# A change to a kernel

A Trainium2 kernel in raw Bass. Each change is traced through the code before it is run; then its result is given, and at the end why.

## The inputs

From the reference program:

~~~python
D_MODEL = 1024
BATCH = 1
SEQ = 512
DEPTH = 1
HEAD_DIM = D_MODEL // 16
RET_HEADS = 8
NSA_HEADS = 8
NSA_KV_GROUPS = 2
HEADS_PER_GROUP = NSA_HEADS // NSA_KV_GROUPS
RET_WIDTH = RET_HEADS * HEAD_DIM
NSA_WIDTH = NSA_HEADS * HEAD_DIM
MIX_WIDTH = RET_WIDTH + NSA_WIDTH
KV_WIDTH = NSA_KV_GROUPS * HEAD_DIM
RET_CHUNK = 128
RET_ROPE_BASE = 10000.0
NSA_ROPE_BASE = 500000.0
ROPE_DIM = HEAD_DIM // 4
CMP_BLOCK = 32
CMP_STRIDE = 16
CMP_HIDDEN = 256
SLC_BLOCK = 64
SLC_TOPK = 16
WINDOW = 512
NSA_QBLK = 64
NEG = -1e30
BIG = 1e9
EPS = 1e-6
SPLITS = (RET_WIDTH, RET_WIDTH, RET_WIDTH, RET_WIDTH, NSA_WIDTH, 6 * KV_WIDTH, 3 * NSA_HEADS, NSA_WIDTH)
PROJ_WIDTH = sum(SPLITS)
CHUNK = 64
HEAD_DIM_2 = 64
H_SB = 8
H_CH = 8
W_SB = H_SB * HEAD_DIM_2
W_CH = H_CH * HEAD_DIM_2
MIX_WIDTH_2 = W_SB + W_CH
LOOKBACK = 8
BAND = (LOOKBACK + 1) * CHUNK
REL_CLIP = 128
Q_BLOCK = 128
D_FF = 2816
PLE_DIM = 256
NEG_INF = -1e30
_drawn_inputs = setup_inputs
def setup_inputs(seed=0):
    out = dict(first_inputs(seed))
    for name, value in second_inputs(seed + 1).items():
        if name != "x":
            out[name + "_2"] = value
    return out
def setup_inputs(seed=0):
    import zlib
    import numpy as np
    out = dict(_drawn_inputs(seed))
    spreads = {}
    factors = {'g_post': 2.729,
     'cmp_pe_k': 8.0,
     'cmp_w1_k': 2.773,
     'cmp_w2_k': 2.838,
     'cmp_pe_v': 4.865,
     'rel_bias_2': 8.0,
     'g_ffn2_pre_2': 2.855,
     'g_ffn2_post_2': 4.161}
    for name, (base, spread) in spreads.items():
        noise = np.random.default_rng([zlib.crc32(name.encode()), seed]).standard_normal(out[name].shape)
        drawn = base * np.exp(spread * noise) if base else spread * noise
        out[name] = __import__('jax').numpy.asarray(drawn.astype(out[name].dtype))
    for name, factor in factors.items():
        out[name] = (out[name] * factor).astype(out[name].dtype)
    return out
~~~

## The kernel

This version passes the check below. Parts that the changes do not touch are left out, as marked.

~~~python
from contextlib import ExitStack
import numpy as np
import concourse.bass as bass
from concourse import mybir
P = 128
SEQ = 512
DM = 1024
KT = DM // P
TT = SEQ // P
HD = 64
NH = 8
FF = 2816
# ... lines 13 to 47 left out
def build(nc, a):
    with ExitStack() as ctx:
# ... lines 50 to 191 left out
        def wait(eng, s, value):
            if value > 0:
                eng.wait_ge(*((s.sem, s.base + value) if isinstance(s, Event) else (s, value)))
# ... lines 195 to 229 left out
        E = {n: Event(n) for n in (
            "silu_c converted ada_dot gain_cols x_sq angle sines x_stats u_t u_hi u_lo "
            "y_copy y_sq y_sum y_st y_ln y_rstd y_t x_new nu_hi nu_lo n_sq n_sum n_st n_ln n_rstd half "
# ... lines 233 to 413 left out
                E["n_sum"].mark(nc.gpsimd.tensor_tensor(T[4][:, h], T[2][:, h] if k == 1 else T[4][:, h],
                                                        T[2 + k % 2][:, h], ALU.add))
# ... lines 416 to 494 left out
        def _(act):
# ... lines 496 to 525 left out
            def n_rms(t):
                wait(act, E["n_st"], 2 * t + 2)
                E["n_ln"].mark(f(T[6][:, cols_of(t)], B[5][:, cols_of(t)], ACT.Ln, scale=1.0 / DM, bias=EPS))
                wait(act, E["n_ln"], t + 1)
                E["n_rstd"].mark(f(T[6][:, cols_of(t)], T[6][:, cols_of(t)], ACT.Exp, scale=-0.5))
# ... lines 531 to 652 left out
                    if 3 <= m < N + 3:
                        for s in range(2):
                            u = 2 * (m - 3) + s
                            i = units[u]["i"]
                            wait(act, tag["tr"], u + 1)
                            wait(act, tag["pv"], u - 3)
                            tag["hi"].mark(f(AH2[:, u % 4, 0:(i + 1) * P], PT_BANK[s][:, 0:(i + 1) * P], ACT.Copy))
                    if m < N:
                        for s in range(2):
                            u = 2 * m + s
                            L, S = units[u]["L"], S_RING[u % 8]
                            wait(act, tag["max"], u + 1)
                            if units[u]["bias"] is None:
                                wait(act, tag["tr"], u - 7)
                                src, scale = S_BANK[u % 4], 1.0
                            else:
                                src, scale = S, -1.0
                            tag["exp"].mark(f(S[:, 0:L], src[:, 0:L], ACT.Exp, scale=scale,
                                              bias=NMAX[:, u % 8:u % 8 + 1], accum_out=SUMS[:, u % 8:u % 8 + 1]))
            def nsa_ahead(m):
                if m == 0:
                    gn_std(2)
                    gn_x(3)
                if m == 1:
                    gn_sq(3)
                if m == 2:
                    for g in range(2):
                        wait(act, E["cmp_st"], g + 1)
                        E["cmp_sc"].mark(f(SCT[:, g, :], B[g][:, :], ACT.Copy))
                    gn_hi(2)
                if m == 3:
                    gn_std(3)
                if m == 5:
                    gn_hi(3)
                if m == 6:
                    wait(act, E["cmp_sub"], 1)
                    E["cmp_exp"].mark(f(SCB[:, :, :, :], SCB[:, :, :, :], ACT.Exp))
                if m in (10, 11):
                    wait(act, E["cmp_t"], m - 9)
                    E["cmp_tc"].mark(f(PTC[:, m - 10, :], PT_BANK[m - 10][:, :], ACT.Copy))
                if m >= 12 and (m - 12) % 8 == 0:
                    j = (m - 12) // 8
                    for s in range(2):
                        wait(act, NSA["pv"], 16 * j + 15 + s)
                        wait(act, at_lo, (j // 2) * (1 + s))
                        at_x.mark(f(T[10 + s][pair_rows(j), :], B[s][0:HD, :], ACT.Copy))
                if m in (21, 37):
                    for s in range(2):
                        wait(act, at_m, 2 * (m // 37) + s + 1)
                        at_hi.mark(f(UH[:, 4 + m // 37 + 2 * s, :], T[10 + s][:, :], ACT.Copy))
                if m == 37:
                    hi_of_weights(D_P2 + 4)
                    hi_of_weights(D_P2 + 5)
                if m in (29, 31):
                    hi_of_weights(D_P2 + (m - 29) // 2)
                if m == 35:
                    hi_of_weights(D_P2 + 2)
                    hi_of_weights(D_P2 + 3)
            softmax_pairs(NSA_UNITS, NSA, nsa_ahead)
            def project_out(phase, d0, t, scale, up):
                table_set(EXP_LN_SET)
                for m in range(8):
                    if m + 6 < 8:
                        hi_of_weights(d0 + m + 6)
                    wait(act, E["half"], 4 * t + m + 1)
                    y_out(t, m, B[uses[phase, m][0]], Y_H)
                    if phase == "p2" and 3 <= m < 7:
                        hi_of_weights(up + m - 3)
                y_rms(t)
                for m in range(8):
                    act.wait_ge(mm, d0 + m + 1)
                    if phase == "p6" and m == 0:
                        hi_of_weights(up)
                        hi_of_weights(up + 1)
                    elif phase == "p6" and m < 3:
                        hi_of_weights(up + m + 1)
                    y_out(t + 1, m, B[uses[phase, 8 + m][0]], Y_H)
                    for k in ((), (), (0,), (1, 2), (3, 4), (5,), (6,), (7,))[m]:
                        next_hi(t, k, scale)
                y_rms(t + 1)
# ... lines 733 to 740 stand in the diff
                    if j >= 2:
                        hi_of_weights(d0 + j + 2)
                    if j % 2 == 0:
                        act.wait_ge(f_g, n0 + j // 2 + 1)
                        f(T[2 + j // 2][:, :], T[j // 2][:, :], ACT.Silu).then_inc(f_s, 1)
                    else:
                        act.wait_ge(f_h, n0 + j // 2 + 1)
                        f(HH[:, j // 2, :], T[5][:, :], ACT.Copy).then_inc(f_hh, 1)
                c4 = d0 // 4
                with act.Fori(1, 11) as i:
                    for j in range(4):
                        nxt = (j + 2) % 4
                        act.wait_ge(raw_here[nxt], i * 16 + 16 * (c4 + 1 + (j >= 2)))
                        f(WH[:, nxt, :], RAW[:, nxt, :], ACT.Copy).then_inc(w_hi, 1)
                        if j % 2 == 0:
                            act.wait_ge(f_g, i * 2 + (n0 + j // 2 + 1))
                            f(T[2 + j // 2][:, :], T[j // 2][:, :], ACT.Silu).then_inc(f_s, 1)
                        else:
                            act.wait_ge(f_h, i * 2 + (n0 + j // 2 + 1))
                            f(HH[:, i * 2 + j // 2, :], T[5][:, :], ACT.Copy).then_inc(f_hh, 1)
            def mlp_down(d0, t, scale):
                table_set(EXP_LN_SET)
                for c in range(16):
                    hi_of_weights(d0 + c + 2)
                    if scale is None and c == 8:
                        act.wait_ge(ple_here, 16)
                        E["pt_hi"].mark(f(PTH[:, :, :], PLT[:, :, :], ACT.Copy))
                for m in range(8):
                    if m + 2 < 8:
                        hi_of_weights(d0 + 16 + m + 2)
                    wait(act, E["half"], 4 * t + m + 1)
                    y_out(t, m, B[DOWN_BANK[m]], Y_U)
                hi_of_weights(d0 + 24)
                hi_of_weights(d0 + 25)
                for n, m in enumerate(SECOND_HALF):
                    act.wait_ge(mm, d0 + 16 + n + 1)
                    y_out(t + 1, n, B[DOWN_BANK[m]], Y_U, m)
                    if scale is not None and n < 2:
                        hi_of_weights(d0 + 26 + n)
                    if n == 0:
                        y_rms(t)
                    for k in ((), (), (0,), (1, 2), (3,), (4,), (5,), (6, 7))[n]:
                        next_hi(t, k, scale)
                    if scale is None and n in (2, 4):
                        hi_of_weights(D_PG + n // 2 - 1)
            project_out("p2", D_P2, 0, VECS[:, V_F1PRE:V_F1PRE + 8], D_F1)
            mlp_up(D_F1, 0, 1, VECS[:, V_F1PRE:V_F1PRE + 8])
            mlp_down(D_D1, 2, VECS[:, V_MPRE:V_MPRE + 8])
# ... lines 789 to 796 stand in the diff
                wait(act, E["sb_m"], u + 1)
                chain.done(f(z, z, ACT.Exp))
                E["sb_l"].mark(f(z, z, ACT.Ln, bias=1.0))
            def sb_weights(u):
                L = sb_len(u)
                wait(act, E["sb_zz"], u + 1)
                wait(act, E["sb_lo"], u - 3)
                E["sb_p"].mark(f(P_RING[u % 4][:, 0:L], sb_bank(u)[:, 0:L], ACT.Exp))
            def sb_weights_hi(u):
                L = sb_len(u)
                wait(act, E["sb_pm"], u + 1)
                wait(act, E["sb_pv"], u - 3)
                E["sb_hi"].mark(f(AHS[:, u % 4, 0:L], P_RING[u % 4][:, 0:L], ACT.Copy))
            for c in range(8):
                if c >= 2:
                    hi_of_weights(D_P5 + c + 2)
                if c == 7:
                    hi_of_weights(D_P5 + 10)
                wait(act, E["p5_q"], c + 1)
                E["p5_hi"].mark(f(P5_HI[c], T[c % 2][:, :], ACT.Copy))
            hi_of_weights(D_P5 + 11)
            def head_out(tag, h, Y, done, count):
                p = h // 2
                wait(act, done, count)
                tag["y"].mark(f(Y[pair_rows(h), p, :], B[h % 2][0:HD, :], ACT.Copy))
                if h % 2 == 1:
                    wait(act, tag["y"], h + 1)
                    if tag is SBN:
                        wait(act, tag["sum"], p - 1)
                    tag["sq"].mark(f(SQA[:, SQ_SLOT[tag["y"]][p], :], Y[:, p, :], ACT.Square))
            def heads_rstd(tag, bank, tile):
                wait(act, tag["st"], 2)
                tag["ln"].mark(f(tile[:, :], bank[:, :], ACT.Ln, scale=1.0 / SEQ, bias=EPS))
                wait(act, tag["ln"], 1)
                tag["std"].mark(f(tile[:, :], tile[:, :], ACT.Exp, scale=-0.5))
            def heads_hi(tag, p, tiles, MH):
                wait(act, tag["m"], p + 1)
                tag["hi"].mark(f(MH[:, p, :], tiles[p % 2][:, :], ACT.Copy))
            def stick_breaking(n):
                for v, (due, t, bank, (VH, VL), closes) in enumerate(V_TILES):
                    if due == n:
                        if closes:
                            act.wait_ge(mm, D_P5 + 12 if v < 4 else D_P6)
                        else:
                            wait(act, vb_done, v + 1 - v // 4)
                        E["p5_vhi"].mark(f(VH[:, t, :], B[bank][:, :], ACT.Copy, scale=RT[:, t:t + 1]))
                if n >= 11 and n % 8 in (3, 4):
                    head_out(SBN, 2 * ((n - 11) // 8) + n % 8 - 3, YA, E["sb_pv"], n - 4)
                if 0 <= n - 3 < 32:
                    sb_weights_hi(n - 3)
                if n < 32:
                    sb_exp_log(n)
                if 0 <= n - 2 < 32:
                    sb_weights(n - 2)
                if n in P5_EVICT:
                    wait(act, E["p5_q"], P5_EVICT[n] + 1)
                    E["p5_hi"].mark(f(P5_HI[P5_EVICT[n]], T[P5_EVICT[n] % 2][:, :], ACT.Copy))
                if n in P5_SPLIT:
                    hi_of_weights(D_P5 + P5_SPLIT[n])
            table_set(EXP_LN_SET)
            act.wait_ge(x_saved, 32)
            for n in range(32):
                stick_breaking(n)
            def band_ahead(m):
                if m < 5:
                    stick_breaking(32 + m)
                if m == 6:
                    heads_rstd(SBN, B[7], T[11])
                if m in (9, 11, 13, 15):
                    heads_hi(SBN, (m - 9) // 2, T[2:4], MAH)
                if m >= 8 and m % 4 == 0:
                    p = (m - 8) // 4
                    for s in range(2):
                        head_out(BDN, 2 * p + s, YB, BAND["pv"], 8 * p + 7 + s)
                if m == 16:
                    hi_of_weights(D_P6)
                if m == 19:
                    hi_of_weights(D_P6 + 1)
                    hi_of_weights(D_P6 + 2)
            softmax_pairs(BAND_UNITS, BAND, band_ahead)
# ... lines 877 to 1318 left out
                    sb_weights_lo(n - 3)
                if 0 <= n - 1 < 32:
                    sb_soft_lo(n - 1)
                if n - 1 in P5_EVICT:
                    i = P5_EVICT[n - 1]
                    wait(dve, E["p5_hi"], i + 1)
                    E["p5_lo"].mark(tt(P5_LO[i], T[i % 2][:, :], P5_HI[i], ALU.subtract))
                if n - 1 in P5_SPLIT:
                    lo_of_weights(D_P5 + P5_SPLIT[n - 1])
                if n < 32:
                    sb_soft(n)
            for n in range(32):
                stick_breaking(n)
            def heads_scaled(tag, p, Y, gain, tile, tiles):
                wait(dve, tag["lo"], p - 1)
                tag["m"].mark(stt(tiles[p % 2][:, :], Y[:, p, :], VEC2[:, gain + p:gain + p + 1], tile[:, :], ALU.mult, ALU.mult))
            def heads_lo(tag, p, tiles, MH, ML):
                wait(dve, tag["hi"], p + 1)
                tag["lo"].mark(tt(ML[:, p, :], tiles[p % 2][:, :], MH[:, p, :], ALU.subtract))
            def band_ahead(m):
                if m < 4:
                    stick_breaking(32 + m)
                if m in (8, 10, 12, 14):
                    wait(dve, SBN["std"], 1)
                    heads_scaled(SBN, (m - 8) // 2, YA, V2_SB, T[11], T[2:4])
                if m in (9, 11, 13, 15):
                    heads_lo(SBN, (m - 9) // 2, T[2:4], MAH, MAL)
                if m == 17:
                    lo_of_weights(D_P6)
                if m == 19:
                    lo_of_weights(D_P6 + 1)
                    lo_of_weights(D_P6 + 2)
            softmax_pairs(BAND_UNITS, BAND, band_ahead)
            for m in range(3, 6):
                lo_of_weights(D_P6 + m)
            wait(dve, BDN["std"], 1)
            for p in range(5):
                if p < 4:
                    heads_scaled(BDN, p, YB, V2_BAND, T[10], T[4:6])
                if p >= 1:
                    heads_lo(BDN, p - 1, T[4:6], MBH, MBL)
            project_out(D_P6, 4, VECS[:, V_MPOST:V_MPOST + 8], VEC2[:, V2_F2PRE:V2_F2PRE + 8], D_F2)
            mlp_up(D_F2, 22)
            chain.done(ts(SC[:, :], VEC2[:, V2_F2POST:V2_F2POST + 8], 0.5, None, ALU.mult))
            mlp_down(D_D2, 6, SC, None)
            wait(dve, E["y_rstd"], 8)
            for n in range(KT + 2):
                next_u(7, n, Y_U, SC, None)
                if n in (6, 9):
                    lo_of_weights(D_PG + n // 3)
            PLE_GAIN = VEC2[:, V2_PLE:V2_PLE + 8]
            for n in range(16):
                m, h = n % 8, cols_of(n // 8)
                wait(dve, E["pl_s"], n + 1)
                pl_y.mark(tt(YE[:, m, h], EP[:, m, h], T[m % 2][:, h], ALU.mult))
                if n < 4:
                    lo_of_weights(D_PG + 4 + n)
                if n == 9:
                    wait(dve, E["y_rstd"], 9)
                if 10 <= n < 16:
                    next_u(8, n - 10, YE, PLE_GAIN, None, last_stage=True)
            for n in range(6, KT + 1):
                next_u(8, n, YE, PLE_GAIN, None, last_stage=True)
            wait(dve, E["y_rstd"], 10)
            for n in range(KT + 1):
                next_u(9, n, YE, PLE_GAIN, None, last_stage=True)
        @block.tensor
        def _(pe):
            mat = nc.tensor.matmul
            def stats(k, bank):
                wait(pe, E["x_sq"], k + 1)
                E["x_stats"].mark(mat(bank[:, :], ONES, SQ[:, k % 4, :], start=(k == 0), stop=(k == KT - 1)))
            def y_stats(t):
                h = cols_of(t)
                wait(pe, E["y_sum"], 6 * t + 6)
                if t in (3, 7):
                    wait(pe, E["y_copy"], 8 * t + 8)
                E["y_st"].mark(mat(B[4][:, h], ONES, T[7][:, h], start=True, stop=False))
                wait(pe, E["y_sq"], 8 * t + KT)
                E["y_st"].mark(mat(B[4][:, h], ONES, T[9][:, h], start=False, stop=True))
            def n_stats(t):
                h, c = cols_of(t), t
                wait(pe, E["n_sum"], 6 * c + 6)
                E["n_st"].mark(mat(B[5][:, h], ONES, T[4][:, h], start=True, stop=False))
                wait(pe, E["n_sq"], 8 * c + KT)
                E["n_st"].mark(mat(B[5][:, h], ONES, T[3][:, h], start=False, stop=True))
            def keep_clock(n, operand, bank):
                for _ in range(n):
                    mat(bank[:, :], operand[:, 0:P], operand, start=True, stop=True)
            def wtile(W, d, n, width=P):
                return W[:, d % SLOTS, n * width:(n + 1) * width]
            def bank_of(phase, n):
                bank, freed = uses[phase, n]
                if freed is not None:
                    wait(pe, *freed)
                return B[bank]
            def feature_chunk(d, out, uh, ul):
                pe.wait_ge(w_lo, d + 1)
                for k in range(KT):
                    ins = mm3(out[:, :], wtile(WH, d, k), wtile(WL, d, k), uh(k), ul(k), k == 0, k == KT - 1)
                ins.then_inc(mm, 1)
            def first_chunks():
                pe.wait_ge(w_lo, 1)
                keep_clock(12, KEPT[KEPT_AT["p1"][0]][0][:, 0:SEQ], B[4])
                for k, d in FIRST_STEPS:
                    wait(pe, E["u_lo"], k + 1)
                    pe.wait_ge(w_lo, d + 1)
                    hi, lo = kept_weights("p1", d) if d < 4 else (WH[:, d % SLOTS, :], WL[:, d % SLOTS, :])
                    ks = slice(k * P, (k + 1) * P)
                    ins = mm3((bank_of("p1", d) if k == 0 else B[d])[:, :], hi[:, ks], lo[:, ks], UH[:, k, :], UL[:, k, :],
                              k == 0, k == KT - 1)
                    if k == KT - 1:
                        ins.then_inc(mm, 1)
            def half_chunk(d, out, uh, ul, t, done, ready=None, between=None, tiles=range(KT)):
                h = cols_of(t)
                hi, lo = kept_weights(*PHASE_OF[d]) if d in PHASE_OF else (WH[:, d % SLOTS, :], WL[:, d % SLOTS, :])
                pe.wait_ge(w_lo, d + 1)
                for k in tiles:
                    if ready is not None:
                        ready(k)
                    if between is not None and k == 5:
                        between()
                    ks = slice(k * P, (k + 1) * P)
                    ins = mm3(out[:, h], hi[:, ks], lo[:, ks], uh(k)[:, h], ul(k)[:, h], k == 0, k == KT - 1)
                if done is mm:
                    ins.then_inc(mm, 1)
                elif done is not None:
                    done.mark(ins)
            def u_ready(t):
                return lambda k: wait(pe, E["nu_lo"], 8 * t + k + 1)
            def token_chunk(d, q, N):
                pe.wait_ge(w_lo, d + 1)
                for kk in range(2):
                    k = 2 * q + kk
                    for t in range(TT):
                        cols = slice(t * P, (t + 1) * P)
                        ins = mm3(B[4 + t][:, 0:N], UH[:, k, cols], UL[:, k, cols], wtile(WH, d, kk, N), wtile(WL, d, kk, N),
                                  k == 0, k == KT - 1)
                ins.then_inc(mm, 1)
            u_in = (lambda k: UH[:, k, :]), (lambda k: UL[:, k, :])
            wait(pe, E["converted"], 1)
            keep_clock(24, UH[:, KT - 1, :], B[4])
            pe.wait_ge(vecs_here, 32)
            wait(pe, E["silu_c"], 1)
            for n in range(2):
                cols = slice(n * SEQ, (n + 1) * SEQ)
                E["x_stats"].mark(mat(CROW_P[:, cols], ONES[0:1, :], CROW[0:1, cols], start=True, stop=True))
            for k in range(KT):
                stats(k, B[5])
            for d in range(32):
                kind = P1_KIND[d]
                if kind == TOK:
                    if d % 4 == 0:
                        wait(pe, E["q_mul"], 4 if d == 12 else 8)
                        wait(pe, E["v_lo"], 4 if d > 16 else 0)
                    token_chunk(d, d % 4, 512 if d < 16 else 280)
                elif d < FIRST:
                    if d == 0:
                        first_chunks()
                else:
                    out = bank_of("p1", d)
                    feature_chunk(d, out, *u_in)
            wait(pe, E["q_mul"], 14)
            wait(pe, E["gates"], 8)
            wait(pe, E["k_flat"], 16)
            wait(pe, E["v_lo"], 8)
# ... lines 1485 to 1919 left out
~~~

## The check

Each version is built for the chip and then run in the instruction-level simulator with its race detector on. The run must end, and the outputs must be finite and agree with the reference within bounds. A version can fail by a data race, a semaphore race, a deadlock, NaN or inf, wrong values, a read of memory that it has not written, or a refusal by the build. The simulator fills memory that was never written with NaN and refuses most reads of bytes that still belong to an earlier tile. The race detector takes semaphore waits and drains, with what follows from them, as order. Queue order serves between TensorE's matmuls and transposes, except in the row-tile case below; on another engine it does not order a compute instruction's write after an earlier compute instruction's read, whatever the distance. It also counts as data races, when nothing orders them, two engines on one PSUM bank and 32-partition quadrant, reads included; two matmuls from different row tiles of one tiling mode into one bank and quadrant; and two Pool instructions in which different Q7 cores both read or both write the same 16 partitions, the cores being counted from each operand's start partition. A wait on an engine's compute instruction covers its earlier compute instructions. Most reads of SBUF or PSUM bytes last written under another tensor's name are refused, padding included.

## Change 1, to the kernel above

~~~diff
--- before.py
+++ after.py
@@ -733,8 +733,7 @@
             def mlp_up(d0, n0, t, scale):
                 for k in range(KT):
                     next_hi(t, k, scale)
-                    if k == 3:
-                        n_rms(t - 1)
+                n_rms(t - 1)
                 n_rms(t)
                 table_set(SILU_SET)
                 for j in range(4):
@@ -789,8 +788,7 @@
             y_rms(3)
             for k in range(KT):
                 next_hi(3, k, VECS[:, V_MPRE:V_MPRE + 8])
-                if k == 4:
-                    n_rms(2)
+            n_rms(2)
             n_rms(3)
             def sb_exp_log(u):
                 z = SP_RING[u % 4][:, 0:sb_len(u)]
~~~

### Trace

1. The hunks.
 - Hunk 1, `mlp_up` on ScalarE: `n_rms(t - 1)` leaves its place after `next_hi(t, 3)` and now follows `next_hi(t, 7)`, directly before `n_rms(t)`. It touches B[5], T[6], and events n_st, n_ln and n_rstd.
 - Hunk 2, before the stick-breaking phase: `n_rms(2)` leaves its place after `next_hi(3, 4)` and now follows `next_hi(3, 7)`, directly before `n_rms(3)`. Same buffers and events.

2. Event counts. `n_rms(t)` waits `E["n_st"], 2 * t + 2`, marks n_ln, waits `t + 1`, marks n_rstd. For `mlp_up(D_F1, 0, 1, ...)` the calls are n_rms(0) then n_rms(1): waits n_st 2 and 4, n_ln 1 and 2. For hunk 2, n_rms(2) waits n_st 6 and n_ln 3, and n_rms(3) waits n_st 8 and n_ln 4. The order of t is unchanged, so every count still names the same instruction. No semaphore value moves.

3. T[6] reuse. Ln writes `T[6][:, cols_of(t)]`, and Exp reads and rewrites it after `wait(act, E["n_ln"], t + 1)`. Tiles 0 and 1 use different column halves. Nothing closer together than before touches the same half, and the wait on n_ln closes the Ln-to-Exp pair.

4. Can the delay deadlock? ScalarE now issues next_hi(t, 4..7) before n_rms(t-1). This would be a cycle only if something that those next_hi calls wait for waited, directly or through other engines, for n_ln or n_rstd of tile t-1. `next_u` and the VectorE `mlp_up` are left out. On TensorE, `u_ready` waits only on nu_lo, and `n_stats` waits only on n_sum and n_sq. The printed lines show no cycle, and moving a wait on n_st later cannot itself block n_st.

5. PSUM bank 5. ScalarE reads `B[5][:, cols_of(t)]` in Ln. TensorE writes `mat(B[5][:, h], ONES, T[4][:, h], start=True, stop=False)` and then `mat(B[5][:, h], ONES, T[3][:, h], start=False, stop=True)`, with h = cols_of(t). The halves for t-1 and t are different columns of one bank over all partitions. The Trainium skill's PSUM page says two engines in one bank and quadrant collide even at disjoint columns. So is Ln(t-1) ordered before the matmuls of n_stats(t)?

6. Direct waits of `n_stats(1)`: n_sum 12 and n_sq 16. Neither names n_ln or n_rstd. The n_sum producer is the printed Pool add over T[4], T[2] and T[3], whose operands show no dependence on T[6]. Nothing in these lines carries Ln(0).

7. How could the order have held before? `half_chunk` calls `ready(k)`, which is `wait(pe, E["nu_lo"], 8 * t + k + 1)`, and calls `between()` at k == 5 after that wait. nu_lo for k = 5 requires the ScalarE high part for k = 5. Before the change that instruction came after n_rms(t-1) (placed at k == 3 or k == 4), and a wait on an engine's compute instruction covers its earlier compute instructions. A stats pair issued after nu_lo of tile t at k = 5 or later was therefore ordered after Ln(t-1). The exact calls that pass `between` are left out, but both old positions lie before this point.

8. After the change, for t = 1: ScalarE issues next_hi(1,0) to next_hi(1,7), then Ln(0), Exp(0), Ln(1), Exp(1). Even nu_lo 16 covers ScalarE only through next_hi(1,7). TensorE can reach the n_st matmuls of tile 1 while Ln(0) is reading B[5]. Between Ln(0) and the `n_st >= 4` wait, ScalarE marks only n_ln and n_rstd of tile 0, so only a wait on these could order the write. `n_stats` contains none. Ln(0) waits n_st 2, which orders it after n_stats(0) and not before n_stats(1).

9. The other places. Hunk 2 has the same shape: next_hi(3,7) no longer covers Ln(2), and n_stats(3) writes the other half of B[5], waiting n_sum 24 and n_sq 32. The second `mlp_up`, over D_F2, has the same body. Any later user of B[5] is still behind the final n_rms only where it waits on that, and those lines are left out.

10. Weighing. Counts, T[6] and values stay sound: the halves are disjoint and the Ln input would be right in a plain simulation. The lost order is Ln(t-1) reading bank 5 against the TensorE write of n_stats(t) into the same bank and quadrants, first met at t = 1 in the first `mlp_up`. An unseen wait on n_ln or n_rstd upstream of n_sum could rescue it, and a deadlock through unseen VectorE lines is less likely. The forecast is a data race, a PSUM bank conflict.

Verdict before the run: it fails with a data race (chance of passing: 12 in 100).

### Result

The version failed with a data race.

~~~text
PsumBankConflict: PSUM bank conflict (core 0): PE WRITE(B5) and the earlier Activation READ(B5) both use PSUM bank 5, partitions 0-31, and nothing orders them: the earlier instruction is Activation instruction #435 and engine PE is only synchronized with Activation instructions through #433.
Prior Instruction I-2412 : ACT Activation wait:S[n_st]>=2 out=[dt.float32@T6_181_set:[[512, 128], [1, 256]]] in=[dt.float32@B5_set:[[512, 128], [1, 256]], 0.000001, 0.0009765625, 0] func=ActivationFunctionType.Ln  update:S[n_ln]++1
Current Instruction I-9527 :  PE Matmult wait:S[n_sum]>=12 out=[dt.float32@B5_set+256:[[512, 128], [1, 256]]] in=[dt.float32@T4_179_set+256:[[512, 128], [1, 256]], dt.float32@CONST_199_set+256:[[640, 128], [1, 128]]] start_tensor_calc=True stop_tensor_calc=False tile_size=(128, 128) tile_position=(0, 0)  update:S[n_st]++1
~~~

## Trying a fix

Step 8 found this fault. I-9527, waiting `n_sum` 12, is the first matmul of `n_stats(1)`. I-2412, waiting `n_st` 2, is Ln(0), Activation #435; PE is synchronized only through #433. A repair can order every `n_stats(t)` after Ln(t-1), hunk 2 included.

~~~diff
--- before.py
+++ after.py
@@ -1397,4 +1397,5 @@
             def n_stats(t):
                 h, c = cols_of(t), t
+                wait(pe, E["n_ln"], t)
                 wait(pe, E["n_sum"], 6 * c + 6)
                 E["n_st"].mark(mat(B[5][:, h], ONES, T[4][:, h], start=True, stop=False))
~~~

Count t of `n_ln` is marked by Ln(t-1), so both matmuls follow its read of B[5]; t = 0 emits no wait. Ln(t-1) needs only the earlier `n_st` pair and the preceding `next_hi` calls. The risk is a cycle if one of those, or a left-out VectorE line before it, needs later TensorE work. A left-out B[5] or T[6] user could also have leaned on the old order. Both seem less likely than a pass. Chance of passing: 84 in 100.

The patched version passed the check.

The run bears out the missing order and shows no deadlock; it was not made on a chip. The patch cures the fault: it orders the pair itself and keeps both moved calls. At even t from 2 the wait may only repeat an order, as those Ln calls were not moved. TensorE now holds `n_stats(t)` and what follows behind Ln(t-1), which gives up their overlap. No run tested hunk 2 alone.

## Why change 1 failed

The deciding rule is that two engines on one PSUM bank and quadrant need an order, even at disjoint columns; the check's text and the Trainium skill's PSUM page state it. Before the change TensorE's `nu_lo` waits likely carried that order, though the call site of `n_stats` is left out. A chip could be harmed: overlapping accesses give a PSUM_COLLISION error and wrong data for the reader. Whether they overlap in time was not run.

The trace in hindsight. The forecast was right. Steps 5, 6 and 8 decided it, and they hold. Recounted, `n_st` 2, 4, 6 and 8, `n_sum` 24 and `n_sq` 32 hold too.

Step 7 rested on left-out VectorE lines and an unseen `between` call, and step 4's absence of deadlock on left-out lines too. The result settles the doubt in step 10: no unseen wait orders the pair. Step 9's twin at tile 3 was not reported. The patched version covers it with the wait for `n_ln` 3.

To carry over. When a PSUM read is moved later on its engine, find what ordered it before the next access to that bank and quadrant from another engine, often a wait that covered it by queue position. Check that this wait or another one, directly or through other engines, still covers the read, even where the columns are disjoint.
